# Cross-attention score stage: PSUM bank assignment, score lead and waits on the tensor engine, and placement of the next weight split on the vector engine

A Trainium2 kernel in raw Bass, reviewed for correctness before it was run.

## The reference

~~~python
import jax, jax.numpy as jnp
from jax import lax
import numpy as np
D_MODEL = 1024
BATCH = 1
SEQ = 1024
DEPTH = 1
N_MEM = 256
ML_HEADS = 4
ML_DIM = 1024
ML_HEAD_DIM = ML_DIM // ML_HEADS
ML_CHUNK = 128
HG_EXPAND = 128
HG_DIM = 1024
HG_HEADS = HG_DIM // HG_EXPAND
HG_VDIM = HG_DIM // HG_HEADS
HG_CHUNK = 64
X_HEADS = 4
X_HEAD_DIM = D_MODEL // X_HEADS
D_FF = 2816
CONV_W = 3
EPS = 1e-6
IN_SPLITS = (2 * ML_DIM, ML_DIM, ML_DIM, 4 * ML_HEADS,
             HG_DIM, HG_DIM, HG_DIM, HG_DIM, HG_DIM,
             D_MODEL, D_MODEL)
IN_DIM = 4 * ML_DIM + 4 * ML_HEADS + 5 * HG_DIM + 2 * D_MODEL
kernel_name = "hybrid_mlstm_hgrn2_gated_merge_encoder"
def rmsnorm(x, g):
    xf = x.astype(jnp.float32)
    y = xf * lax.rsqrt(jnp.mean(xf * xf, axis=-1, keepdims=True) + EPS)
    return (y * g.astype(jnp.float32)).astype(x.dtype)
def dwconv(x, w, b):
    c = x.shape[-1]
    k = w.shape[0]
    y = lax.conv_general_dilated(x, w[:, None, :].astype(x.dtype), window_strides=(1,),
                                 padding=[(k // 2, k // 2)],
                                 dimension_numbers=('NWC', 'WIO', 'NWC'),
                                 feature_group_count=c)
    return y + b.astype(x.dtype)
def to_heads(t, h):
    b, s, c = t.shape
    return t.reshape(b, s, h, c // h).transpose(0, 2, 1, 3)
def head_rmsnorm(t, g):
    b, h, s, d = t.shape
    t = t.transpose(0, 2, 1, 3)
    y = t * lax.rsqrt(jnp.mean(t * t, axis=-1, keepdims=True) + EPS)
    return y.reshape(b, s, h * d) * g.astype(jnp.float32)
def split_cols(t, sizes):
    out, o = [], 0
    for n in sizes:
        out.append(t[..., o:o + n])
        o += n
    return out
def to_chunks(t, l):
    nc = t.shape[2] // l
    return jnp.moveaxis(t.reshape(t.shape[:2] + (nc, l) + t.shape[3:]), 2, 0)
def from_chunks(t):
    t = jnp.moveaxis(t, 0, 2)
    return t.reshape(t.shape[:2] + (t.shape[2] * t.shape[3],) + t.shape[4:])
def mlstm_scan(q, k, v, log_i, log_f):
    b_, h_, s_, d = q.shape
    l = ML_CHUNK
    causal = jnp.tril(jnp.ones((l, l), dtype=bool))
    def step(carry, inp):
        c_st, n_st, m_st = carry
        qc, kc, vc, ic, fc = inp
        bcum = jnp.cumsum(fc, axis=-1)
        log_d = jnp.where(causal, bcum[..., :, None] - bcum[..., None, :] + ic[..., None, :], -jnp.inf)
        m_inter = bcum + m_st[..., None]
        m_t = jnp.maximum(m_inter, jnp.max(log_d, axis=-1))
        dmat = jnp.exp(log_d - m_t[..., None])
        sc = jnp.einsum('bhtd,bhsd->bhts', qc, kc) * dmat
        w_inter = jnp.exp(m_inter - m_t)
        num = jnp.einsum('bhts,bhsv->bhtv', sc, vc) + w_inter[..., None] * jnp.einsum('bhtk,bhkv->bhtv', qc, c_st)
        den = jnp.sum(sc, axis=-1) + w_inter * jnp.einsum('bhtk,bhk->bht', qc, n_st)
        hc = num / jnp.maximum(jnp.abs(den), jnp.exp(-m_t))[..., None]
        g_end = bcum[..., -1]
        log_w = g_end[..., None] - bcum + ic
        m_new = jnp.maximum(g_end + m_st, jnp.max(log_w, axis=-1))
        wgt = jnp.exp(log_w - m_new[..., None])
        decay = jnp.exp(g_end + m_st - m_new)
        c_new = decay[..., None, None] * c_st + jnp.einsum('bhs,bhsk,bhsv->bhkv', wgt, kc, vc)
        n_new = decay[..., None] * n_st + jnp.einsum('bhs,bhsk->bhk', wgt, kc)
        return (c_new, n_new, m_new), hc
    init = (jnp.zeros((b_, h_, d, d), jnp.float32), jnp.zeros((b_, h_, d), jnp.float32),
            jnp.zeros((b_, h_), jnp.float32))
    xs = (to_chunks(q, l), to_chunks(k, l), to_chunks(v, l), to_chunks(log_i, l), to_chunks(log_f, l))
    _, hs = lax.scan(step, init, xs)
    return from_chunks(hs)
def hgrn2_scan(q, k, v, log_f):
    b_, h_, s_, dk = q.shape
    dv = v.shape[-1]
    l = HG_CHUNK
    causal = jnp.tril(jnp.ones((l, l), dtype=bool))[:, :, None]
    def step(s_st, inp):
        qc, kc, vc, fc = inp
        bcum = jnp.cumsum(fc, axis=-2)
        rel = bcum[:, :, :, None, :] - bcum[:, :, None, :, :]
        dec = jnp.exp(jnp.where(causal, rel, -jnp.inf))
        att = jnp.einsum('bhtk,bhtsk,bhsk->bhts', qc, dec, kc)
        oc = jnp.einsum('bhts,bhsv->bhtv', att, vc) + jnp.einsum('bhtk,bhkv->bhtv', qc * jnp.exp(bcum), s_st)
        b_end = bcum[:, :, -1]
        kd = kc * jnp.exp(b_end[:, :, None] - bcum)
        s_new = jnp.exp(b_end)[..., None] * s_st + jnp.einsum('bhsk,bhsv->bhkv', kd, vc)
        return s_new, oc
    init = jnp.zeros((b_, h_, dk, dv), jnp.float32)
    xs = (to_chunks(q, l), to_chunks(k, l), to_chunks(v, l), to_chunks(log_f, l))
    _, os_ = lax.scan(step, init, xs)
    return from_chunks(os_)
def flip(t):
    return jnp.flip(t, axis=2)
def setup_inputs(seed: int = 0) -> dict:
    key = jax.random.key(seed)
    ks = jax.random.split(key, 26)
    f32 = jnp.float32
    def nrm(k, shape, scale):
        return jax.random.normal(k, shape, f32) * scale
    def gain(k, shape):
        return 1.0 + 0.02 * jax.random.normal(k, shape, f32)
    fbias_mask = jnp.array([0.0, 1.0, 0.0, 1.0], f32)[:, None]
    ml_gate_b = (fbias_mask * jnp.linspace(3.0, 6.0, ML_HEADS, dtype=f32)[None, :])[None] \
        + nrm(ks[6], (DEPTH, 4, ML_HEADS), 0.1)
    return {
        "x": nrm(ks[0], (BATCH, SEQ, D_MODEL), 1.0),
        "mem": nrm(ks[1], (BATCH, N_MEM, D_MODEL), 1.0),
        "norm_mix_g": gain(ks[2], (DEPTH, D_MODEL)),
        "w_in": nrm(ks[3], (DEPTH, D_MODEL, IN_DIM), D_MODEL ** -0.5),
        "ml_conv_w": nrm(ks[4], (DEPTH, CONV_W, 2 * ML_DIM), CONV_W ** -0.5),
        "ml_conv_b": nrm(ks[5], (DEPTH, 2 * ML_DIM), 0.02),
        "ml_gate_b": ml_gate_b,
        "ml_norm_g": gain(ks[7], (DEPTH, ML_DIM)),
        "hg_lb": nrm(ks[8], (2, DEPTH + 1, HG_DIM), 0.1),
        "hg_norm_g": gain(ks[9], (DEPTH, HG_DIM)),
        "w_branch_m": nrm(ks[10], (DEPTH, ML_DIM, D_MODEL), ML_DIM ** -0.5),
        "w_branch_h": nrm(ks[11], (DEPTH, HG_DIM, D_MODEL), HG_DIM ** -0.5),
        "w_out": nrm(ks[12], (DEPTH, D_MODEL, D_MODEL), D_MODEL ** -0.5),
        "norm_x_g": gain(ks[13], (DEPTH, D_MODEL)),
        "norm_mem_g": gain(ks[14], (DEPTH, D_MODEL)),
        "w_q_x": nrm(ks[15], (DEPTH, D_MODEL, D_MODEL), D_MODEL ** -0.5),
        "w_kv_x": nrm(ks[16], (DEPTH, D_MODEL, 2 * D_MODEL), D_MODEL ** -0.5),
        "w_o_x": nrm(ks[17], (DEPTH, D_MODEL, D_MODEL), D_MODEL ** -0.5),
        "norm_ffn_g": gain(ks[18], (DEPTH, D_MODEL)),
        "w_up": nrm(ks[19], (DEPTH, D_MODEL, 2 * D_FF), D_MODEL ** -0.5),
        "ffn_conv_w": nrm(ks[20], (DEPTH, CONV_W, D_FF), CONV_W ** -0.5),
        "ffn_conv_b": nrm(ks[21], (DEPTH, D_FF), 0.02),
        "w_down": nrm(ks[22], (DEPTH, D_FF, D_MODEL), D_FF ** -0.5),
        "norm_final_g": gain(ks[23], (D_MODEL,)),
    }
def reference(x, mem, norm_mix_g, w_in, ml_conv_w, ml_conv_b, ml_gate_b, ml_norm_g, hg_lb,
              hg_norm_g, w_branch_m, w_branch_h, w_out, norm_x_g, norm_mem_g, w_q_x, w_kv_x,
              w_o_x, norm_ffn_g, w_up, ffn_conv_w, ffn_conv_b, w_down, norm_final_g):
    f32 = jnp.float32
    dt = x.dtype
    bsz, seq, _ = x.shape
    lb_all = jnp.cumsum(jax.nn.softmax(hg_lb.astype(f32), axis=1), axis=1)
    for l in range(DEPTH):
        z = rmsnorm(x, norm_mix_g[l])
        proj = z @ w_in[l]
        (ml_qk, ml_v, ml_o, ml_g, hg_q, hg_ff, hg_fb, hg_i, hg_g,
         gate_m, gate_h) = split_cols(proj, IN_SPLITS)
        qk = jax.nn.silu(dwconv(ml_qk, ml_conv_w[l], ml_conv_b[l]))
        q_m = to_heads(qk[..., :ML_DIM], ML_HEADS).astype(f32)
        k_m = to_heads(qk[..., ML_DIM:], ML_HEADS).astype(f32) * (ML_HEAD_DIM ** -0.5)
        v_m = to_heads(ml_v, ML_HEADS).astype(f32)
        gates = (ml_g.reshape(bsz, seq, 4, ML_HEADS) + ml_gate_b[l].astype(dt)).astype(f32)
        gates = gates.transpose(2, 0, 3, 1)
        h_fwd = mlstm_scan(q_m, k_m, v_m, gates[0], jax.nn.log_sigmoid(gates[1]))
        h_bwd = flip(mlstm_scan(flip(q_m), flip(k_m), flip(v_m), flip(gates[2]),
                                flip(jax.nn.log_sigmoid(gates[3]))))
        y_m = (head_rmsnorm(h_fwd + h_bwd, ml_norm_g[l]) * jax.nn.sigmoid(ml_o.astype(f32))).astype(dt)
        lb = lb_all[:, l].reshape(2, HG_HEADS, 1, HG_EXPAND)
        q_h = to_heads(jax.nn.silu(hg_q), HG_HEADS).astype(f32)
        v_h = to_heads(hg_i, HG_HEADS).astype(f32)
        f_fwd = lb[0] + (1.0 - lb[0]) * jax.nn.sigmoid(to_heads(hg_ff, HG_HEADS).astype(f32))
        f_bwd = lb[1] + (1.0 - lb[1]) * jax.nn.sigmoid(to_heads(hg_fb, HG_HEADS).astype(f32))
        o_fwd = hgrn2_scan(q_h, 1.0 - f_fwd, v_h, jnp.log(f_fwd))
        o_bwd = flip(hgrn2_scan(flip(q_h), flip(1.0 - f_bwd), flip(v_h), flip(jnp.log(f_bwd))))
        y_h = (head_rmsnorm(o_fwd + o_bwd, hg_norm_g[l]) * jax.nn.silu(hg_g.astype(f32))).astype(dt)
        merged = jax.nn.sigmoid(gate_m) * (y_m @ w_branch_m[l]) + jax.nn.sigmoid(gate_h) * (y_h @ w_branch_h[l])
        x = x + merged @ w_out[l]
        u = rmsnorm(x, norm_x_g[l])
        mn = rmsnorm(mem, norm_mem_g[l])
        q_x = (u @ w_q_x[l]).reshape(bsz, seq, X_HEADS, X_HEAD_DIM)
        kv = (mn @ w_kv_x[l]).reshape(bsz, N_MEM, 2, X_HEADS, X_HEAD_DIM)
        scores = jnp.einsum('bshd,bmhd->bhsm', q_x.astype(f32), kv[:, :, 0].astype(f32)) * (X_HEAD_DIM ** -0.5)
        probs = jax.nn.softmax(scores, axis=-1).astype(dt)
        att = jnp.einsum('bhsm,bmhd->bshd', probs, kv[:, :, 1]).reshape(bsz, seq, D_MODEL)
        x = x + att @ w_o_x[l]
        u = rmsnorm(x, norm_ffn_g[l])
        up = u @ w_up[l]
        a = dwconv(up[..., :D_FF], ffn_conv_w[l], ffn_conv_b[l])
        x = x + (jax.nn.gelu(a) * up[..., D_FF:]) @ w_down[l]
    return rmsnorm(x, norm_final_g)
_drawn_inputs = setup_inputs
def setup_inputs(seed=0):
    import zlib
    import numpy as np
    out = dict(_drawn_inputs(seed))
    spreads = {}
    factors = {'norm_mix_g': 3.933,
     'ml_conv_b': 64.0,
     'ml_norm_g': 21.671,
     'hg_lb': 8.0,
     'hg_norm_g': 8.0,
     'norm_x_g': 8.0,
     'norm_mem_g': 8.0,
     'norm_ffn_g': 14.424,
     'ffn_conv_b': 19.316,
     'norm_final_g': 8.441}
    for name, (base, spread) in spreads.items():
        noise = np.random.default_rng([zlib.crc32(name.encode()), seed]).standard_normal(out[name].shape)
        drawn = base * np.exp(spread * noise) if base else spread * noise
        out[name] = __import__('jax').numpy.asarray(drawn.astype(out[name].dtype))
    for name, factor in factors.items():
        out[name] = (out[name] * factor).astype(out[name].dtype)
    return out
~~~

## The kernel before

This version passed the check below.

Parts that the change does not touch are left out, as marked.

~~~python
from contextlib import ExitStack
import concourse.bass as bass
from concourse import mybir
ALU = mybir.AluOpType
ACT = mybir.ActivationFunctionType
F32 = mybir.dt.float32
F32R = mybir.dt.float32r
U8 = mybir.dt.uint8
AX_X = mybir.AxisListType.X
P = 128
D = 1024
T = 1024
M = 256
KT = D // P
NT = T // P
HALF = T // 2
BC = 256
FF = 2816
EPS = 1e-6
ML_HEADS, HG_HEADS, X_HEADS = 4, 8, 4
XN = 6
LEVELS = 7
ROWS = 36
BWD = 32
GATE_COL = 4096
HG_T_COL, HG_N_COL, MERGE_COL = 4112, 7184, 9232
class Blk:
# ... lines 28 to 30 left out
    def ahead(self, k):
        return Blk(self.base + k, self.i, self.step)
    def count(self, k=0):
        return self.i * self.step + (self.base + 1 + k) if self.step else self.base + 1 + k
    def slot_dmas(self):
        c = 16 * (self.base // 2 + 1)
        return self.i * (8 * self.step) + c if self.step else c
    def unit(self, u, k=0):
        c = FIRST_UNITS + 4 * (self.base - k - KV - 1) + u + 1
        return self.i * (4 * self.step) + c if self.step else c
KV = 8
FIRST_UNITS = KV + 2
B_HGT = KV + 1
B_HGN = B_HGT + 12
B_ML = B_HGN + 8
B_GATE = B_ML + 16
B_BRANCH = B_GATE + 8
B_OUT = B_BRANCH + 8
B_Q = B_OUT + 4
B_O = B_Q + 4
B_FF = B_O + 4
NFF = FF // BC
FF_TURNS = (NFF - 3) // 2
class Group:
    def __init__(self, g, i=None):
        self.g, self.i = g, i
    def times(self, m, c=0):
        c += m * self.g
        return c if self.i is None else self.i * (2 * m) + c
    def block(self, n):
        return Blk(n) if self.i is None else Blk(n, self.i, 6)
    def up(self, half, offset=0):
        g = self.g + offset
        return self.block(B_FF + (half if g == 0 else 3 * g - 1 + half))
    def down(self, before):
        return self.block(B_FF + 3 * self.g + (2 if before == 0 else 1))
    def unit(self, half, u, offset=0):
        return self.times(8, FIRST_UNITS + 4 * (B_FF - KV - 1 + half) + 8 * offset + u + 1)
class Line:
    def __init__(self, eng, sem):
        self.eng, self.sem, self.n = eng, sem, 0
    def __call__(self, ins):
        self.n += 1
        ins.then_inc(self.sem, 1)
        self.eng.wait_ge(self.sem, self.n)
    def free(self, ins):
        self.n += 1
        ins.then_inc(self.sem, 1)
    def restart(self):
        self.eng.sem_clear(self.sem)
        self.n = 0
def signal(eng, ins, sem, value):
    ins.then_inc(sem, 1)
    eng.wait_ge(sem, value)
def view(t, off, *dims):
    a = t[:]
    return bass.AP(a.tensor, off, [list(a.ap[0])] + [list(d) for d in dims])
def at(i, n):
    return slice(i, i + n) if isinstance(i, int) else bass.ds(i, n)
def half_view(t, h, n=T):
    return view(t, h * n // 2, [n + n // 2 - h * n, 2], [1, n // 2])
def half_chunks(t, h):
    return view(t, h * HALF, [T + HALF - h * T, 2], [P, NT // 2], [1, P])
def score_bank(r):
    return 4 + r % 2
def prob_bank(r):
    return 6 + r % 2
def level_tot(l):
    return sum(2 * (T >> k) for k in range(1, l))
def build(nc, A, out):
    x, mem = A["x"][0], A["mem"][0]
    w_in = A["w_in"][0].rearrange("(k p) n -> p k n", p=P)
    def wk(name):
        return A[name][0].rearrange("(k p) n -> p k n", p=P)
    with ExitStack() as ctx:
        def sb(name, shape, dt=F32, c=ctx):
            return c.enter_context(nc.sbuf_tensor(name, shape, dt))
        def sem(name):
            return ctx.enter_context(nc.semaphore(name))
        def dram(name, shape):
            return nc.dram_tensor(name, shape, F32, kind="Internal").ap()
        gT = dram("gate_rows", [16, T])
        rowsD = dram("decay_rows", [2, ROWS, T])
        hT = dram("hg_T", [3072, T])
        hN = dram("hg_N", [T, 2048])
        mT = dram("ml_T", [2048, T])
        mN = dram("ml_N", [T, 2048])
        mgT = dram("merge_gates_T", [2048, T])
        yT_d = dram("branch_T", [2048, T])
        mergedT = dram("merged_T", [D, T])
        x2_d = dram("x_after_mix", [T, D])
        x3_d = dram("x_after_attention", [T, D])
        attT_d = dram("attended_T", [D, T])
        kxT_d = dram("mem_keys_T", [D, M])
        vx_d = dram("mem_values", [M, D])
        ident = sb("ident", [P, P])
        lmask = sb("lmask", [P, LEVELS, P], U8)
        cmask = sb("cmask", [P, 2, P])
        ones = sb("ones", [P, P])
        sel8 = sb("sel8", [ROWS, 8])
        gate_bias = sb("gate_bias", [ROWS, 2])
        lb = sb("lb", [P, 2, HG_HEADS])
        lb_rest = sb("lb_rest", [P, 2, HG_HEADS])
        lb_h = sb("lb_h", [P, 2, 2])
        colT = sb("colT", [P, 200])
        lb_raw = colT[:, 0:32].rearrange("p (d l h) -> p d l h", d=2, l=2)
        hg_g, ml_g, mcb = colT[:, 32:40], colT[:, 40:48], colT[:, 48:64]
        mcw = colT[:, 64:112].rearrange("p (w k) -> p w k", w=3)
        fcb = colT[:, 112:134]
        fcw = colT[:, 134:200].rearrange("p (w k) -> p w k", w=3)
# ... lines 141 to 162 left out
        def norm_bufs(tag, c):
            return dict(xt=sb("xt" + tag, [P, 4, D], F32, c), xn=sb("xn" + tag, [P, 2, D], F32, c),
                        junk=sb("junk" + tag, [P, D], F32, c), gb=sb("gb" + tag, [P, 2, D], F32, c))
        with ExitStack() as c:
# ... lines 167 to 179 left out
        with ExitStack() as c:
# ... lines 181 to 183 left out
            Y = sb("Y", [P, 2, T], F32, c)
            tot = sb("tot", [P, 2 * (T - NT)], F32, c)
            X = sb("X", [P, 2, T], F32, c)
# ... lines 187 to 193 left out
        with ExitStack() as c:
# ... lines 195 to 206 left out
            C = sb("C", [P, 2, 2, BC + 1], F32, c)
# ... lines 208 to 218 left out
        with ExitStack() as c:
            acc = sb("acc", [P, NT, D], F32, c)
            with ExitStack() as c1:
                kx = sb("kx", [P, 8, M], F32, c1)
                vx = sb("vx", [P, 2, D], F32, c1)
                with ExitStack() as c2:
                    PT = sb("PT", [P, 2, T], F32, c2)
# ... lines 226 to 237 left out
        ps = ctx.enter_context(nc.psum_tensor("ps", [P, 8, 512], F32))
        psw = ps[:, :, :].rearrange("p b n -> p (b n)")
        const_ld, param_ld, g2_ld, ones_done, col_tr, col_ready, col_done, w_ld0 = [
            sem(n) for n in ("const_ld", "param_ld", "g2_ld", "ones_done", "col_tr", "col_ready", "col_done", "w_ld0")]
        w_ld1, w_hi, w_lo, unit_done, ev_done, st0, st1, kv_st0 = [
            sem(n) for n in ("w_ld1", "w_hi", "w_lo", "unit_done", "ev_done", "st0", "st1", "kv_st0")]
        kv_st1, id_ld, g_ld, n_sq, n_rs, n_mul, n_tr = [
            sem(n) for n in ("kv_st1", "id_ld", "g_ld", "n_sq", "n_rs", "n_mul", "n_tr")]
# ... lines 246 to 265 left out
        gt_ld1, gt_sig, br_done, br_st0, br_st1, kx_ld, a_sc, a_mx = [
            sem(n) for n in ("gt_ld1", "gt_sig", "br_done", "br_st0", "br_st1", "kx_ld", "a_sc", "a_mx")]
        a_exp, a_nrm, a_tr, a_pt, a_att, a_ev, a_st, acc_ld = [
            sem(n) for n in ("a_exp", "a_nrm", "a_tr", "a_pt", "a_att", "a_ev", "a_st", "acc_ld")]
        f_conv, f_gelu, f_mul, f_hi, f_lo, f_dn, f_acc, fin_sq = [
            sem(n) for n in ("f_conv", "f_gelu", "f_mul", "f_hi", "f_lo", "f_dn", "f_acc", "fin_sq")]
# ... lines 272 to 285 left out
        def _(sp):
            def weights(b, src):
                if b.step or b.base >= 2:
                    sp.wait_ge(w_lo, b.count(-2))
                sp.dma_start(w4[:, b.slot], src).then_inc(w_ld[b.slot], 16)
# ... lines 291 to 327 left out
            for j in range(4):
                weights(Blk(B_BRANCH + 2 * j), wbh[:, :, j * BC:(j + 1) * BC])
                weights(Blk(B_BRANCH + 2 * j + 1), wbm[:, :, j * BC:(j + 1) * BC])
                if j == 0:
                    sp.wait_ge(h_st, 128)
                    sp.wait_ge(unit_done, Blk(B_GATE + 7).unit(3))
                    for n, (k, w) in enumerate(((2, 1), (3, 1), (4, 2), (6, 2), (0, 2))):
                        src = yT_d[D + k * P:D + (k + w) * P, :].rearrange("(k p) t -> p k t", p=P)
                        sp.dma_start(a_raw[:, k:k + w], src).then_inc(ya_ld[min(n, 3)], 16)
            for b0, name in ((B_OUT, "w_out"), (B_Q, "w_q_x"), (B_O, "w_o_x")):
                for j in range(4):
                    if b0 == B_O and j == 2:
                        sp.wait_ge(unit_done, Blk(B_Q + 3).unit(3))
                        for n in range(3):
                            if n != 1:
# ... lines 343 to 369 left out
        def _(pool):
# ... lines 371 to 422 left out
            def ml_cols(j, k):
                return at(j * BC + k * D if isinstance(j, int) else pool.snap(j * BC + k * D), BC)
            def load_mq(j):
                pool.dma_start(mq[:], mT[ml_cols(j, 0), :].rearrange("(k p) t -> p k t", p=P)).then_inc(m_q_ld, 16)
# ... lines 427 to 435 left out
            def hg_pool(h, last):
                line.restart()
                if not last:
                    pool.wait_ge(h_init, h + 1)
                    load_q(h + 1)
# ... lines 441 to 461 left out
                signal(pool, pool.tensor_tensor(rstd[:, 1], rstd[:, 1], negh[:].to_broadcast([P, 8]), ALU.pow), h_rs, h + 1)
                if not last:
                    pool.wait_ge(h_o, h + 1)
                    load_v(h + 1)
# ... lines 466 to 487 left out
            def ml_pool(j, first, last=False):
# ... lines 489 to 491 left out
                for s in range(NT):
# ... lines 493 to 508 left out
                    if s == 0:
                        if not first:
                            pool.wait_ge(m_st, j * 16)
                        pool.dma_start(mo[:], mN[:, ml_cols(j, 1)].rearrange("(c p) n -> p c n", p=P)).then_inc(m_o_ld, 16)
                        if not last:
                            pool.wait_ge(m_sc, j + 1)
                            load_mk(j + 1)
                        else:
                            pool.wait_ge(m_sc, ML_HEADS)
                            pool.wait_ge(h_st, 128)
                            pool.dma_start(mk[:], yT_d[D:D + BC, :].rearrange("(k p) t -> p k t", p=P)).then_inc(y_ld, 16)
                    if s == NT // 2 and not last:
                        pool.wait_ge(m_in, j * NT + NT // 2)
                        load_rows(Em, 0, j + 1, 0, m_e_ld[0])
# ... lines 523 to 558 left out
            for c in range(2):
                pool.wait_ge(br_st[c], 48)
            pool.wait_ge(unit_done, Blk(B_BRANCH + 6).unit(3))
            operand_loads(a_raw, mergedT, range(KT - 2), a_ld)
            pool.wait_ge(unit_done, Blk(B_BRANCH + 7).unit(3))
            for j in range(4):
                pool.dma_start(acc[:, :, j * BC:(j + 1) * BC], x[:, j * BC:(j + 1) * BC].rearrange("(t p) n -> p t n", p=P)) \
# ... lines 566 to 570 left out
            for t in range(NT):
                norm_rs(10 + t)
            pool.wait_ge(a_pt, 8 * X_HEADS)
            pool.wait_ge(op_lo, 4 * KT)
            pool.dma_start(na["gb"][:], A["norm_ffn_g"].to_broadcast([P, D])).then_inc(g2_ld, 16)
# ... lines 576 to 584 left out
        def _(act):
            line = Line(act, act_line)
            def split_hi(b, sem=None, value=None):
# ... lines 588 to 590 left out
                elif b.step or b.base >= KV + 3:
                    act.wait_ge(unit_done, b.ahead(-2).unit(3))
                elif b.base >= 2:
                    act.wait_ge(unit_done, FIRST_UNITS if b.base == KV + 2 else b.base - 1)
                signal(act, act.activation(whi[:, b.slot], w4[:, b.slot], ACT.Copy), w_hi, b.count())
            def unit_out(b, u):
                act.wait_ge(unit_done, b.unit(u))
                signal(act, act.activation(ev[:, u], ps[:, u], ACT.Copy), ev_done, b.unit(u))
            def norm_sq(w, bufs):
# ... lines 600 to 793 left out
            def ml_act(j, step, last=False):
# ... lines 795 to 798 left out
                def gate_unit(k):
                    blk, u = b[k // 4], k % 4
                    c = u // 2
                    if u % 2 == 0:
                        act.wait_ge(st[c], j * 32 + 16 * (29 - c + k // 4))
                    act.wait_ge(unit_done, blk.unit(u))
                    signal(act, act.activation(ev[:, u], ps[:, u % 2], ACT.Copy), ev_done, blk.unit(u))
                    if u % 2:
# ... lines 807 to 904 left out
            for j in range(X_HEADS):
# ... lines 906 to 928 left out
                for u in range(4) if j < X_HEADS - 1 else ():
                    act.wait_ge(a_sc, 8 * j + 8)
                    unit_out(Blk(B_Q + j + 1), u)
                if j and j < X_HEADS - 1:
                    act.wait_ge(a_st, 16 * j)
                for d in range(2):
                    act.wait_ge(a_att, 2 * j + 1 + d)
                    attended = psw[:, 2048 + d * D:2048 + (d + 1) * D]
                    if j < X_HEADS - 1:
                        signal(act, act.activation(atS[:, d], attended, ACT.Copy), a_ev, 2 * j + 1 + d)
                    else:
                        signal(act, act.activation(a_hi[:, KT - 2 + d], attended, ACT.Copy), op_hi, 4 * KT - 1 + d)
                if j < X_HEADS - 1:
                    act.dma_start(attT_d[j * BC:(j + 1) * BC, :].rearrange("(d p) t -> p d t", p=P), atS[:]).then_inc(a_st, 16)
            for n in range(4):
                split_hi(Blk(B_O + n + 1))
            norm_act(18)
            def split_down(g, before):
                split_hi(g.down(before), unit_done, g.unit(before == 0, 3))
            def split_up(g, half, offset=0):
                n = g.g + offset
                if half == 0:
                    split_hi(g.up(0, offset), unit_done, g.unit(n != 1, 3, offset - 1))
                elif n < 2:
                    split_hi(g.up(1, offset), unit_done, g.unit(1, 3, offset - 1))
                else:
                    split_hi(g.up(1, offset), f_dn, g.times(16, 16 * (offset - 1)))
            def ff_act(g, last=False):
                split_up(g, 1)
                for half in range(2):
# ... lines 959 to 962 left out
                    for u in range(4):
                        act.wait_ge(unit_done, g.unit(half, u))
                        if half:
                            act.wait_ge(f_conv, g.times(2, 1 + u // 2))
                        elif g.g:
                            act.wait_ge(f_mul, g.times(1))
                        else:
                            act.wait_ge(a_sc, 8 * X_HEADS)
                        signal(act, act.activation(ev[:, u], ps[:, u], ACT.Copy), ev_done, g.unit(half, u))
                    if half == 0:
                        act.wait_ge(f_conv, g.times(2, 2))
# ... lines 974 to 978 left out
                act.wait_ge(f_mul, g.times(1, 1))
                if g.g and not last:
                    act.wait_ge(f_dn, g.times(16))
                signal(act, act.activation((z_hi if last else h_hi)[:], ga[:], ACT.Copy), f_hi, g.times(1, 1))
# ... lines 983 to 1000 left out
        def _(dve):
# ... lines 1002 to 1040 left out
            for k in range(4):
# ... lines 1042 to 1049 left out
                if k == 1:
                    dve.wait_ge(grow_act, 1)
                    line(dve.scalar_tensor_tensor(gf[:], gf[:], 0.0, gw[:, 1], ALU.min, ALU.subtract))
                    F_, B_ = slice(0, 4), slice(BWD, BWD + 4)
# ... lines 1054 to 1080 left out
            def conv(x_, y_, w_, k):
                if k == 0:
                    return dve.tensor_scalar(y_[:, 0:T], x_[:, 0:T], w_[1], w_[3], ALU.mult, ALU.add)
                if k == 1:
                    return dve.scalar_tensor_tensor(y_[:, 1:T], x_[:, 0:T - 1], w_[0], y_[:, 1:T], ALU.mult, ALU.add)
                return dve.scalar_tensor_tensor(y_[:, 0:T - 1], x_[:, 1:T], w_[2], y_[:, 0:T - 1], ALU.mult, ALU.add)
            lvl = lambda l: (fkd, 0) if l == 0 else (tot, level_tot(l))
            def hg_start(h):
# ... lines 1089 to 1115 left out
            def hg_dve(h, step, last=False):
# ... lines 1117 to 1139 left out
                def qk_conv(c, k):
                    if k == 0:
                        dve.wait_ge(ev_done, bT.unit(2 * c + 1))
                        if c or step:
                            dve.wait_ge(conv_st, h * 32 + 16 * c)
                    ins = conv(ev[:].rearrange("p u n -> p (u n)")[:, c * T:(c + 1) * T], cv, [cw[:, c, i:i + 1] for i in range(4)], k)
# ... lines 1146 to 1165 left out
                U = lambda d, c: psw[:, 2048 + d * D + c * P:2048 + d * D + (c + 1) * P]
# ... lines 1167 to 1170 left out
                for k in range(1, NT - 1):
# ... lines 1172 to 1176 left out
                    else:
                        signal(dve, ins, h_s, h + 1)
                if not last:
                    hg_start(h + 1)
                else:
# ... lines 1182 to 1189 left out
                for c in range(NT):
# ... lines 1191 to 1194 left out
                    else:
                        signal(dve, ins, h_y, h + 1)
                if not last:
                    key_sums(h + 1)
            hg_start(0)
# ... lines 1200 to 1212 left out
            def ml_dve(j, step, last=False):
                line.restart()
                b = [Blk(B_GATE, j, step), Blk(B_GATE + 1, j, step)]
                for h in range(2):
                    decayed_scores(j, h)
                if not step:
                    dve.wait_ge(h_st, 128)
                for s in range(NT):
# ... lines 1221 to 1249 left out
                    if s == 1:
# ... lines 1251 to 1254 left out
                        line(dve.tensor_copy(gcol[:], ml_g[:, at(f2, 2)]))
                    if s == NT // 2 and not last:
                        input_cols(j + 1)
                        decay_args(j + 1, 0)
                    if s == 5:
                        split_lo(b[1].ahead(1))
                if not last:
                    head_cols(j + 1)
                    decay_args(j + 1, 1)
# ... lines 1264 to 1285 left out
            for n in range(8):
# ... lines 1287 to 1293 left out
                for c in range(2):
                    dve.wait_ge(gt_sig, q + 1)
                    dve.wait_ge(ev_done, Blk(B_BRANCH + n).unit(2 * c + 1))
                    e = ev[:, 2 * c:2 * c + 2].rearrange("p u n -> p (u n)")
                    if n % 2 == 0:
# ... lines 1299 to 1309 left out
            def natural_add(b0, q0):
                w0 = 10 + NT * (q0 // 16)
                def tile(t):
                    norm_lo(w0 + t, t, a_hi, a_lo)
                for n in range(4):
                    split_lo(Blk(b0 + n + 1))
                    if q0 == 0:
                        dve.wait_ge(x_ld[n], 16)
                    for u in range(4):
                        dve.wait_ge(unit_done, Blk(b0 + n).unit(u))
                        a = acc[:, 2 * u:2 * u + 2, n * BC:(n + 1) * BC]
                        dve.tensor_tensor(a, a, ps[:, u].rearrange("p (j n) -> p j n", n=BC), ALU.add).then_inc(res_add, 1)
                        dve.wait_ge(res_add, q0 + 4 * n + u + 1)
                        dve.sem_inc(ev_done, 1)
                        if n == 3 and u == 0:
                            norm_mul(w0, na)
                            norm_mul(w0 + 1, na)
                        elif n == 3 and u == 1:
                            tile(0)
                            norm_mul(w0 + 2, na)
                            norm_mul(w0 + 3, na)
                            tile(1)
                        elif n == 3 and u == 2:
                            tile(2)
                            norm_mul(w0 + 4, na)
                            tile(3)
                            norm_mul(w0 + 5, na)
                for t in range(4, NT):
                    tile(t)
                    if t + 2 < NT:
                        norm_mul(w0 + t + 2, na)
            natural_add(B_OUT, 0)
            for j in range(X_HEADS):
                if j == 0:
                    split_lo(Blk(B_Q + 1))
                for t in range(NT + 1):
                    r = 8 * j + t
                    if t < NT:
                        dve.wait_ge(a_sc, r + 1)
                        line(dve.reduce_max(mx[:, r % 3, 0:1], ps[:, score_bank(r), 0:M], AX_X))
                        signal(dve, dve.tensor_scalar(mx[:, r % 3, 1:2], mx[:, r % 3, 0:1], -BC ** -0.5, None, ALU.mult), a_mx, r + 1)
                    if t >= 1:
                        k = (r - 1) % 3
                        dve.wait_ge(a_exp, r)
                        line(dve.reciprocal(mx[:, k, 2:3], mx[:, k, 2:3]))
                        signal(dve, dve.tensor_scalar(pr[:, k], pr[:, k], mx[:, k, 2:3], None, ALU.mult), a_nrm, r)
                    if j == X_HEADS - 1 and t >= 3:
                        operand_lo(3 * KT + t - 3, a_hi, a_lo, a_raw)
                    if j < X_HEADS - 1 and t == NT // 2:
                        split_lo(Blk(B_Q + j + 2))
            for d in range(2):
                dve.wait_ge(op_hi, 4 * KT - 1 + d)
                signal(dve, dve.tensor_tensor(a_lo[:, KT - 2 + d], psw[:, 2048 + d * D:2048 + (d + 1) * D], a_hi[:, KT - 2 + d],
                                              ALU.subtract), op_lo, 4 * KT - 1 + d)
            natural_add(B_O, 16)
            def down_adds(g, before, ks=range(16)):
                for k in ks:
                    dve.wait_ge(f_dn, g.times(16, k + 1 - 16 * before))
                    a = acc[:, k // 2, (k % 2) * HALF:(k % 2 + 1) * HALF]
                    signal(dve, dve.tensor_tensor(a, a, ps[:, 4 + k % 4], ALU.add), f_acc, g.times(16, k + 1 - 16 * before))
            def ff_dve(g, last=False):
                f = g.times(2)
                f = f if isinstance(f, int) else dve.snap(f)
                line.free(dve.tensor_copy(cw[:, :, 0:3].rearrange("p c w -> p w c"), fcw[:, :, at(f, 2)]))
                line(dve.tensor_copy(cw[:, :, 3:4].rearrange("p c w -> p (c w)"), fcb[:, at(f, 2)]))
                split_lo(g.up(1))
                if g.g:
                    dve.wait_ge(f_hi, g.times(1))
                for c in range(2):
                    dve.wait_ge(ev_done, g.unit(0, 2 * c + 1))
                    for k in range(3):
                        ins = conv(ev[:].rearrange("p u n -> p (u n)")[:, c * T:(c + 1) * T], ga[:, c], [cw[:, c, i:i + 1] for i in range(4)], k)
                        if k < 2:
                            line(ins)
                        else:
                            signal(dve, ins, f_conv, g.times(2, c + 1))
                split_lo(g.down(1) if g.g else g.up(0, 1))
                dve.wait_ge(f_gelu, g.times(1, 1))
                dve.wait_ge(ev_done, g.unit(1, 3))
                signal(dve, dve.tensor_tensor(ga[:].rearrange("p c t -> p (c t)"), ga[:].rearrange("p c t -> p (c t)"),
                                              ev[:].rearrange("p u n -> p (u n)"), ALU.mult), f_mul, g.times(1, 1))
                if g.g:
                    split_lo(g.down(0) if last else g.up(0, 1))
                    down_adds(g, 1, range(4 if last else 16))
                dve.wait_ge(f_hi, g.times(1, 1))
                low, high = (z_lo, z_hi) if last else (h_lo, h_hi)
                signal(dve, dve.tensor_tensor(low[:], ga[:], high[:], ALU.subtract), f_lo, g.times(1, 1))
                if last:
                    down_adds(g, 1, range(4, 16))
            def final(t):
                dve.wait_ge(fin_rs, t + 1)
                signal(dve, dve.scalar_tensor_tensor(acc[:, t], acc[:, t], rstd[:, 1, t:t + 1], gfin[:], ALU.mult, ALU.mult), fin_mul, t + 1)
            ff_dve(Group(0))
            ff_dve(Group(1))
# ... lines 1404 to 1416 left out
        def _(pe):
            def wait_bank(b, u):
                if b.base == B_HGT and not b.step:
                    pe.wait_ge(ev_done, FIRST_UNITS)
                else:
                    pe.wait_ge(ev_done, b.unit(u, 1))
            W = (whi, wlo)
            def half_T(b, u, part, op, done=1):
# ... lines 1425 to 1449 left out
            def half_N(b, u, part, op, o0=None, ks=range(KT)):
# ... lines 1451 to 1455 left out
                for k in ks:
                    if o0 is not None and u == part == 0:
                        pe.wait_ge(op_lo, o0 + k + 1)
                    for q, (sw, mw) in enumerate(((0, 0), (0, 1), (1, 0))):
# ... lines 1460 to 1478 left out
            def kv(n):
# ... lines 1480 to 1482 left out
                if n >= 2:
                    pe.wait_ge(ev_done, n - 1)
                for c in range(2):
                    for k in range(KT):
# ... lines 1487 to 1503 left out
            pe.wait_ge(w_lo, KV + 1)
            pe.wait_ge(ev_done, KV)
            pe.wait_ge(col_ready, 1)
            for u in range(2):
# ... lines 1508 to 1617 left out
            def ml_pe(j, step, last=False):
                b = [Blk(B_GATE, j, step), Blk(B_GATE + 1, j, step)]
                fill = iter([(b[k], u, p) for k in range(2) for u in range(4) for p in range(2)])
                def dense():
                    b_, u, part = next(fill)
                    c, t = u // 2, u % 2
                    if part == 0:
                        pe.wait_ge(ev_done, b_.unit(u - 2))
                        if u == 0:
                            pe.wait_ge(w_lo, b_.count())
# ... lines 1628 to 1631 left out
                    if part:
                        ins.then_inc(unit_done, 1)
                if not step:
                    ml_keys(0)
                    dense()
                    ml_scores(0)
                    dense()
                    pe.wait_ge(ev_done, b[0].unit(-1))
                    pe.wait_ge(m_one, 1)
                pe.wait_ge(m_v_ld, j * 16 + 16)
                for s in range(NT):
# ... lines 1643 to 1659 left out
                    if s < NT - 1:
# ... lines 1661 to 1667 left out
                        dense()
                if not last:
                    ml_keys(j + 1)
                    dense()
# ... lines 1672 to 1682 left out
            def branch_first(b):
# ... lines 1684 to 1686 left out
                for k in range(KT):
# ... lines 1688 to 1692 left out
                    for u in (2, 3, 0, 1) if k == 0 else range(4):
                        if k == u == 0:
                            pe.wait_ge(ev_done, b.unit(-1))
                        c, t = u // 2, u % 2
                        for q, (sw, mw) in enumerate(((0, 0), (0, 1), (1, 0))):
# ... lines 1698 to 1702 left out
                        ins.then_inc(y_rd, 1)
            branch_first(Blk(B_BRANCH))
            first_T(Blk(B_BRANCH + 1), opB, KT)
            for n in range(2, 8):
                whole(half_T, Blk(B_BRANCH + n), opB if n % 2 else opA)
            def natural(b0, o0, w0, done):
                for ks in done:
                    for u in range(4):
                        half_N(Blk(b0), u, 0, opA, o0, ks)
                for u in range(4):
                    half_N(Blk(b0), u, 1, opA)
                for n in range(1, 4):
                    for u in range(4):
                        for part in range(2):
                            half_N(Blk(b0 + n), u, part, opA)
                            if n == 3 and (u, part) >= (1, 1):
                                norm_tr(w0 + 2 * u + part - 3, na)
            natural(B_OUT, 2 * KT, 10, (range(KT - 2), range(KT - 2, KT)))
            for j in range(X_HEADS):
                b = Blk(B_Q + j)
                if j == 0:
                    pe.wait_ge(n_lo, 14)
                    pe.wait_ge(w_lo, b.count())
                    for u in (0, 2, 1, 3):
                        if u == 1:
                            pe.wait_ge(n_lo, 18)
                        for part in range(2):
                            half_T(b, u, part, opA, (1, 2, 0, 1)[u])
                            if u == 0 or (u, part) == (2, 0):
                                norm_tr(15 + part + u, na)
                    pe.wait_ge(kx_ld, 32)
                last = j == X_HEADS - 1
                fill = iter([(Blk(B_Q + j + 1), u, p) for u in range(4) for p in range(2)])
                def dense(t):
                    if not last:
                        half_T(*next(fill), opA)
                    elif t >= NT:
                        for u in range(4):
                            half_N(Blk(B_O), u, 0, opA, 3 * KT, range(4, 5))
                    elif t >= NT // 2:
                        ks = range(0, 2) if t < NT // 2 + 2 else range(2, 4)
                        for u in (0, 1) if t % 2 == 0 else (2, 3):
                            half_N(Blk(B_O), u, 0, opA, 3 * KT, ks)
                def scores(t):
                    r = NT * j + t
                    if t == 0:
                        pe.wait_ge(ev_done, b.unit(3))
                        if j:
                            pe.wait_ge(a_ev, 2 * j - 1)
                    if r >= 2:
                        pe.wait_ge(a_exp, r - 1)
                    for k in range(2):
                        ins = pe.matmul(ps[:, score_bank(r), 0:M], ev[:].rearrange("p u n -> p (u n)")[:, k * T + t * P:k * T + (t + 1) * P],
                                        kx[:, 2 * j + k], start=k == 0, stop=k == 1)
                    ins.then_inc(a_sc, 1)
                for t in range(2):
                    scores(t)
                for t in range(NT):
                    r = NT * j + t
                    if t < NT - 1 or last:
                        dense(t)
                    pe.wait_ge(a_nrm, r + 1)
                    if t >= 2:
                        pe.wait_ge(a_pt, r - 1)
                    elif j and t == 0:
                        pe.wait_ge(a_ev, 2 * j)
                    for c in range(2):
                        ins = pe.transpose(ps[:, prob_bank(r), c * P:(c + 1) * P], pr[:, r % 3, c * P:(c + 1) * P], ident[:])
                    ins.then_inc(a_tr, 1)
                    if t + 2 < NT:
                        scores(t + 2)
                dense(NT)
                pe.wait_ge(a_pt, NT * j + NT)
                for d in range(2):
                    for t in range(2):
                        for c in range(2):
                            ins = pe.matmul(ps[:, 4 + 2 * d + t], vx[:, c, j * BC + d * P:j * BC + (d + 1) * P],
                                            PT[:, c, t * HALF:(t + 1) * HALF], start=c == 0, stop=c == 1)
                    ins.then_inc(a_att, 1)
            natural(B_O, 3 * KT, 18, [range(k, k + 1) for k in range(KT - 3, KT)])
            wd = [w_[:, :, :, :].rearrange("p s k n -> p s (k n)").rearrange("p s (k n) -> p s k n", k=2) for w_ in W]
            HH = (h_hi, h_lo)
            def ff_up(g, half):
                b = g.up(half)
                pe.wait_ge(w_lo, b.count())
                first = g.g == half == 0
                for u in (0, 2, 1, 3) if first else range(4):
                    if first:
                        pe.wait_ge(n_lo, 26 if u % 2 else 22)
                    pe.wait_ge(ev_done, g.unit(half, u - 4))
                    for k in range(KT):
                        if first and k == 4 and u % 2 == 0:
                            norm_tr(23 + u, na)
                        for q, (sw, mw) in enumerate(((0, 0), (0, 1), (1, 0))):
                            ins = pe.matmul(ps[:, u], W[sw][:, b.slot, k, (u // 2) * P:(u // 2 + 1) * P],
                                            opA[mw][:, k, (u % 2) * HALF:(u % 2 + 1) * HALF], start=k == 0 and q == 0, stop=k == KT - 1 and q == 2)
                    if not (first and u == 2):
                        ins.then_inc(unit_done, 2 if first and u == 1 else 1)
                    if first and u == 0:
                        norm_tr(24, na)
            def ff_down(g, before):
                b = g.down(before)
                hid = HH if before else (z_hi, z_lo)
                pe.wait_ge(w_lo, b.count())
                pe.wait_ge(f_lo, g.times(1, 1 - before))
                for m in range(16):
                    t, nh = m // 2, m % 2
                    if g.g > before or m >= 4:
                        pe.wait_ge(f_acc, g.times(16, m - 3 - 16 * before))
                    for k in range(2):
                        for q, (sw, mw) in enumerate(((0, 0), (0, 1), (1, 0))):
                            ins = pe.matmul(ps[:, 4 + m % 4], hid[sw][:, k, t * P:(t + 1) * P], wd[mw][:, b.slot, k, nh * HALF:(nh + 1) * HALF],
                                            start=k == 0 and q == 0, stop=k == 1 and q == 2)
                    ins.then_inc(f_dn, 1)
            def ff_pe(g):
# ... lines 1818 to 1828 left out
_INS = ["x", "mem", "norm_mix_g", "w_in", "ml_conv_w", "ml_conv_b", "ml_gate_b", "ml_norm_g", "hg_lb", "hg_norm_g",
        "w_branch_m", "w_branch_h", "w_out", "norm_x_g", "norm_mem_g", "w_q_x", "w_kv_x", "w_o_x", "norm_ffn_g",
        "w_up", "ffn_conv_w", "ffn_conv_b", "w_down", "norm_final_g"]
def _constants(np):
# ... lines 1833 to 1845 left out
    dirsel[:4, 0] = dirsel[BWD:, 1] = 1.0
    return {"c_dirsel": dirsel, "c_ident": np.eye(P, dtype=np.float32), "c_lmask": level.astype(np.float32),
            "c_cmask": causal.astype(np.float32), "c_reset": reset, "c_onehot": onehot, "c_sel8": sel8}
def kernel(**inputs):
# ... lines 1850 to 1855 left out
    aps = {n: nc.dram_tensor(f"in_{n}", a.shape, mybir.dt.from_np(a.dtype), kind="ExternalInput").ap()
           for n, a in arrays.items()}
    out = nc.dram_tensor("out_x", (1, T, D), F32, kind="ExternalOutput").ap()
    build(nc, aps, out)
    r = _run(nc, [{f"in_{n}": a for n, a in arrays.items()}], core_ids=[0])
    return r.results[0]["out_x"]
~~~

## The change

The change lets the tensor engine start the scores of a head earlier. The first four token tiles need only units 0 and 2 of the query block, so they no longer wait for unit 3, except tile 3 in the last head, whose score bank needs that wait. In the last head no further query projection occupies PSUM banks 0–3, so six score tiles are issued up front into banks 0–5, and the softmax chain no longer waits on the two-bank score rotation. The vector engine's low-part weight split for the block after next moves one token tile later to keep it off the softmax path.

~~~diff
--- before.py
+++ after.py
@@ -91,9 +91,9 @@
     return view(t, h * n // 2, [n + n // 2 - h * n, 2], [1, n // 2])
 def half_chunks(t, h):
     return view(t, h * HALF, [T + HALF - h * T, 2], [P, NT // 2], [1, P])
 def score_bank(r):
-    return 4 + r % 2
+    return 4 + r % 2 if r < NT * (X_HEADS - 1) or r % NT > 5 else r % NT
 def prob_bank(r):
     return 6 + r % 2
 def level_tot(l):
     return sum(2 * (T >> k) for k in range(1, l))
@@ -1354,9 +1354,9 @@
                         line(dve.reciprocal(mx[:, k, 2:3], mx[:, k, 2:3]))
                         signal(dve, dve.tensor_scalar(pr[:, k], pr[:, k], mx[:, k, 2:3], None, ALU.mult), a_nrm, r)
                     if j == X_HEADS - 1 and t >= 3:
                         operand_lo(3 * KT + t - 3, a_hi, a_lo, a_raw)
-                    if j < X_HEADS - 1 and t == NT // 2:
+                    if j < X_HEADS - 1 and t == NT // 2 + 1:
                         split_lo(Blk(B_Q + j + 2))
             for d in range(2):
                 dve.wait_ge(op_hi, 4 * KT - 1 + d)
                 signal(dve, dve.tensor_tensor(a_lo[:, KT - 2 + d], psw[:, 2048 + d * D:2048 + (d + 1) * D], a_hi[:, KT - 2 + d],
@@ -1744,19 +1744,20 @@
                         for u in (0, 1) if t % 2 == 0 else (2, 3):
                             half_N(Blk(B_O), u, 0, opA, 3 * KT, ks)
                 def scores(t):
                     r = NT * j + t
-                    if t == 0:
-                        pe.wait_ge(ev_done, b.unit(3))
-                        if j:
-                            pe.wait_ge(a_ev, 2 * j - 1)
-                    if r >= 2:
+                    if t in (0, 3 if last else NT // 2):
+                        pe.wait_ge(ev_done, b.unit(3 if t else 2))
+                    if j and t == (4 if last else 0):
+                        pe.wait_ge(a_ev, 2 * j - 1)
+                    if r >= 2 and not (last and t < 6):
                         pe.wait_ge(a_exp, r - 1)
                     for k in range(2):
                         ins = pe.matmul(ps[:, score_bank(r), 0:M], ev[:].rearrange("p u n -> p (u n)")[:, k * T + t * P:k * T + (t + 1) * P],
                                         kx[:, 2 * j + k], start=k == 0, stop=k == 1)
                     ins.then_inc(a_sc, 1)
-                for t in range(2):
+                lead = 6 if last else 2
+                for t in range(lead):
                     scores(t)
                 for t in range(NT):
                     r = NT * j + t
                     if t < NT - 1 or last:
@@ -1768,9 +1769,9 @@
                         pe.wait_ge(a_ev, 2 * j)
                     for c in range(2):
                         ins = pe.transpose(ps[:, prob_bank(r), c * P:(c + 1) * P], pr[:, r % 3, c * P:(c + 1) * P], ident[:])
                     ins.then_inc(a_tr, 1)
-                    if t + 2 < NT:
+                    if t + 2 in range(lead, NT):
                         scores(t + 2)
                 dense(NT)
                 pe.wait_ge(a_pt, NT * j + NT)
                 for d in range(2):
~~~

## The check

The check is the build for the chip, then a run in the instruction-level simulator with its race detector on. The run must end, and the outputs must be finite and agree with the reference within bounds. The ways it can end:

A. it passes
B. a data race: two accesses to the same memory (SBUF, PSUM or DRAM) that nothing orders, a PSUM bank conflict among them
C. a semaphore race: a wait that different increments can meet, or an increment or clear that is not ordered with a wait and can change what the wait sees
D. deadlock or hang: instructions wait on each other for ever, whether the build finds the cycle, the simulator stops, or the run times out
E. NaN or inf turns up in an output or on the way
F. wrong values: finite, but they differ from the reference by more than the check allows
G. a read of memory that was never written or still holds another tile's data, or an access out of bounds
H. the build refuses the kernel: no space, an operand or instruction that the hardware rules do not allow, or a check of the builder such as low-precision accumulation
I. the chip stops the program with an error

## The review, before the run

**Query operand `ev`.** Scores for tile t read columns `k*T + t*P`. Tiles 0–3 touch units 0 and 2; tiles 4–7 touch units 1 and 3.
- The wait at t = 0 is `b.unit(2)`, so three evacuations are done.
- `b.unit(3)` is waited at t = 4, or at t = 3 in the last head, before any read of units 1 or 3.
- ScalarE may still be writing unit 3 while tiles 0–2 run, but those are other bytes.
- The next head's `unit_out` still waits `a_sc >= 8*j+8`, and the FFN waits `a_sc >= 32`. Both cover write-after-read on `ev`.

**`ev_done` at j = 0.** Increments come from VectorE (B_OUT) and ScalarE (B_Q). PE issues unit 1 only after `n_lo >= 18`, which follows VectorE's last `sem_inc(ev_done, 1)`. ScalarE's second and later increments therefore come after it, and `b.unit(2)` has one meaning. `n_lo >= 18` also frees banks 4–7 from the norm transposes.

**Score banks, last head (r = 24..31).** The banks are 0,1,2,3,4,5,4,5.
- Banks 0–2 held Q units 0–2, evacuated by `unit(2)`. Bank 3 waits for `unit(3)` at t = 3.
- Banks 4 and 5 held head 2's attended d = 0. `a_ev >= 5` at t = 4 is that copy's count (2*2+1).
- Tile 6 reuses bank 4 after `a_exp >= 29`, which is exp(28), its previous reader. Tile 7 reuses bank 5 after `a_exp >= 30`. The max on VectorE precedes each exp through `a_mx`.
- Transposes stay in banks 6 and 7 behind `a_ev >= 6` and `a_pt`.

**Banks 0–3 against the output projection.** `dense(4)` starts `half_N(Blk(B_O), ...)` in banks 0 and 1, and `dense(5)` in 2 and 3. PE has by then passed `a_nrm >= 28` at t = 3. That count follows exp(27) and every max up to r = 27, so all four score banks have been read. The Trainium skill's PSUM page makes same-bank access by two engines an error; none overlaps here.

**Deadlock.** Scores 2–5 move ahead of transpose 0, but they wait only on `unit(3)` and `a_ev >= 5`, which the old code already awaited before score 0. Scores 6 and 7 keep their positions. `dense(4)` needs `op_lo` 25 and 26 from VectorE's t = 3 and t = 4, whose scores are already issued. `dense(6)` needs 28 from t = 6, whose score follows transpose 4.

**`a_sc` counts.** Non-last heads issue 2 + 6 scores and the last head 6 + 2, always in r order. Every `a_sc >= r+1` still names its own tile.

**`pr` and `mx`, three slots.** This place deserves the least trust. Previously score r followed transpose r-2 on PE, so `a_mx` implied that slot `r % 3` was free. For tiles 3–5 of the last head that implication is gone: exp(27) reuses exp(24)'s slot. Protection must now come from ScalarE's own `a_tr` waits, which are in the omitted lines. ScalarE copies the transposed probabilities in its own stream. A copy one or two tiles behind the exp suffices, since copy t-3 then precedes exp(t). Three slots and PE's `a_pt >= r-1` fit that. `mx` is safe: VectorE waited `a_exp` for r-3 two iterations earlier.

**ScalarE's exp bank.** It is also in omitted lines and should use `score_bank(r)`. The helper exists to be shared, so a fixed bank is unlikely.

**`split_lo` move.** It runs at t = 5 for j = 0..2, in the same order and number. Block B_Q+j+2 is first used by PE in head j+1, or as B_O from the last head's t = 4. SP's later loads only wait longer. ScalarE's matching `split_hi` was already reachable before VectorE's t = 5, so no cycle is added.

**Other.** `last` is defined before `scores`, the conditional expressions parse as intended, shapes and dtypes are unchanged, and the arithmetic is identical.

Chances: A 89%, B 5%, C 1%, D 2%, E 0.5%, F 1.5%, G 0.5%, H 0.5%, I 0%.

Forecast: A

## The result

The version passed the check. It also gave the right result on a Trainium2 chip.

## An earlier try

An earlier version of this change failed with a data race:

~~~text
PsumBankConflict: PSUM bank conflict (core 0): PE WRITE(ps) and the earlier Activation READ(ps) both use PSUM bank 3, partitions 0-31, and nothing orders them: the earlier instruction is Activation instruction #737 and engine PE is only synchronized with Activation instructions through #736. Two engines may not access one 2048-byte PSUM bank within the same 32-partition quadrant at the same time, reads included and whether or not their bytes overlap (here partitions 0-127 on Activation and 0-127 on PE): the bank is one single-ported RAM per partition and the hardware does not arbitrate. On trn2 the NEFF runs to completion and NRT reports TRAINIUM_NC_ERROR_TYPE_PSUM_COLLISION (NRT_EXEC_COMPLETED_WITH_ERR, code 1004), a colliding read can return corrupted data and a colliding Activation or DVE write is mostly dropped; measured for every pairing of a PE write, an Activation read or write and a DVE read or write in one block, clean across quadrants and across banks. Order the two with a semaphore wait, or put them on different banks. (neuron-cc's scheduler fences such pairs, in a pass concourse does not run; Tile serializes the accesses to each PSUM bank.)
[cut]
~~~

From that version to this one:

~~~diff
--- before.py
+++ after.py
@@ -1739,19 +1739,19 @@
                     elif t >= NT:
                         for u in range(4):
                             half_N(Blk(B_O), u, 0, opA, 3 * KT, range(4, 5))
                     elif t >= NT // 2:
                         ks = range(0, 2) if t < NT // 2 + 2 else range(2, 4)
                         for u in (0, 1) if t % 2 == 0 else (2, 3):
                             half_N(Blk(B_O), u, 0, opA, 3 * KT, ks)
                 def scores(t):
                     r = NT * j + t
-                    if t in (0, NT // 2):
+                    if t in (0, 3 if last else NT // 2):
                         pe.wait_ge(ev_done, b.unit(3 if t else 2))
                     if j and t == (4 if last else 0):
                         pe.wait_ge(a_ev, 2 * j - 1)
                     if r >= 2 and not (last and t < 6):
                         pe.wait_ge(a_exp, r - 1)
                     for k in range(2):
                         ins = pe.matmul(ps[:, score_bank(r), 0:M], ev[:].rearrange("p u n -> p (u n)")[:, k * T + t * P:k * T + (t + 1) * P],
                                         kx[:, 2 * j + k], start=k == 0, stop=k == 1)
                     ins.then_inc(a_sc, 1)
~~~

## Which parts matter

Each of these was run through the same check:

- the change without its part at lines 95 to 95 (from `return 4 + r % 2`) of the kernel before: failed with a data race ("PsumBankConflict: PSUM bank conflict (core 0): Activation READ(ps) and the earlier PE WRITE(ps) both use PSUM bank 4, partitions 0-31, and nothing orders them: the earlier instruction is PE instruction #9897 and engine Activation is only synchronized with PE instructions through #9887. Two engines may not access one 2048-byte PSUM bank within the same 32-partition quadrant at the same time, reads included and whether or not their bytes overlap (here partitions 0-127 on PE and 0-127 on Activation): the bank is one single-ported RAM per partition and the h")
- the change without its part at lines 1358 to 1358 (from `if j < X_HEADS - 1 and t == NT // 2:`) of the kernel before: passed the check
- the change without its part at lines 1748 to 1752 (from `if t == 0:`) of the kernel before: deadlocked ("DeadlockException: Deadlock detected! / simulate(): machine quiescent with 23 timeline(s) still parked — deadlock: /   core 0 I-12194: parked on DeviceAcquire { device: Engine { engine: PE, component: WAIT_STAGE }, role: OTHER, parts: DeviceParts { mask: 65535, mode: 0 } }")

## Why

**Bank 3 and `unit(3)`.** In the last head r runs from 24 to 31. `score_bank(r)` gives banks 0, 1, 2, 3, 4, 5, 4, 5. Banks 0–3 held that head's query units, which ScalarE copies out with `act.activation(ev[:, u], ps[:, u], ACT.Copy)`.
- Scores 0–2 go to banks 0–2, so `b.unit(2)` at t = 0 covers them.
- Score 3 goes to bank 3. Its operand lies in units 0 and 2, so the operand needs no further wait, but the bank does.
- `if t in (0, 3 if last else NT // 2):` places `b.unit(3)` before that write.

The earlier try had `if t in (0, NT // 2):`, so score 3 wrote bank 3 knowing only of `unit(2)`. The tool reported a PE write and an earlier Activation read on bank 3, with PE synchronised through #736 and the read being #737. This fits the missing copy of unit 3, and the one-line repair removed the failure.

**Six leading scores need six banks.** The six scores skip the `a_exp` wait through `if r >= 2 and not (last and t < 6):`. With the old `return 4 + r % 2` the run reported a conflict on bank 4 between an Activation read and a PE write. That variant has at least two exposures on bank 4:
- Score 24 reaches bank 4 before the wait on `a_ev` at t = 4, while head 2's attended result may still be read.
- Score 26 reaches bank 4 while the exponential of score 24 may still read it.

The message does not say which one it saw.

**Banks 4 and 5.** Scores 28 and 29 follow `a_ev` >= 5, which is head 2's copy for d = 0 (2*2+1). Scores 30 and 31 come after transposes 28 and 29, which already wait for `a_nrm` 29 and 30. The earlier readers of both banks have therefore finished. Leaving out the `a_ev` wait alone was not run.

**The waits keep the lead alive.** In PE order the leading `scores(0)` to `scores(5)` come first, and the transpose of r = 24 comes after all of them. With the old waits, the score of r = 29 asks for `a_exp` >= 28, which is the exponential of r = 27. That exponential writes `pr` slot 27 % 3 = 0, which r = 24 holds until its transpose. PE, earlier in its own order, would wait for ScalarE, and ScalarE would wait for a transpose that PE has not reached.

That run deadlocked; the part of the message printed shows an instruction parked on PE's wait stage. It names no semaphore. ScalarE's loop is among the lines left out, so PE may have parked at an earlier score.

The deadlock also bears on `pr`. Whichever leading score PE parked at, it asked for the exponential of the score two before it, which PE had already issued, yet that exponential did not come without work later in PE's order. This points to the exponentials being held back by the transposes. The passing run with the race detector on agrees.

**Output projection.** `dense(4)` and `dense(5)` write banks 0–3 only after PE passes `a_nrm` >= 28 at t = 3. By then every reader of scores 24–27 is done.

**The moved `split_lo`.** The version without this part also passed, so correctness does not depend on it. No run shows the time that any part saves.

## On a chip

The version also gave the right result on a Trainium2 chip, so for that run nothing stays open. By the Trainium skill's PSUM page the hardware does not arbitrate two engines on one bank, and reads near the edge of an overlap can be wrong without an error. One correct chip run is therefore weaker evidence about ordering than the race detector's pass together with the waits in the code.

## The review in hindsight

The forecast was right. The deciding step was to list the last head's banks as "0,1,2,3,4,5,4,5" and to give each bank its previous reader. "Bank 3 waits for `unit(3)` at t = 3" is exactly the ordering that the earlier try lacked. The same walk covered banks 4 and 5 through `a_ev >= 5`, and banks 0–3 against the output projection through `a_nrm >= 28`.

The review named the three `pr` slots as the least trusted place and rested them on ScalarE waits in lines left out. That was a fair limit. The run with the old waits, which deadlocked, supports the guess, because its likeliest reading is that the exponentials there could not go on without the transposes.

One point was left implicit. The review listed the waits of scores 2–5 but did not say that their old `a_exp` waits cannot all stay once six scores precede the first transpose. Working out that r = 29 would need the exponential of r = 27 would have shown this.

## What to carry to other kernels

When a matmul stream moves into PSUM banks that another stage has just used, derive each wait twice: once from the operand the matmul reads and once from the earlier accesses by other engines to the bank it writes. Both must hold before the matmul, so a wait that serves both belongs at the earlier of the two places; here the operand allowed the wait on unit 3 at t = 4 and the bank required it at t = 3. When more work is issued ahead of a consumer, check the bank rotation and the waits together: here, with the rest of the change in place, the old rotation raced and the old waits deadlocked.
